# A change to a kernel

A Trainium2 kernel in Tile for eight cores. Each change is traced through the code before it is run; then its result is given, and at the end why.

## The inputs

From the reference program:

~~~python
D_MODEL = 1024
BATCH = 1
SEQ = 1024
DEPTH = 2
GRID_W = 64
CTX_LEN = 256
N_MIXERS = 2
D_RNN = 1024
RG_HEADS = 8
RG_BLOCK = D_RNN // RG_HEADS
RG_CONV = 4
RG_C = 8.0
POOL_WINDOWS = (2, 4, 8, 16)
N_POOL_GROUPS = len(POOL_WINDOWS)
POOL_GROUP = D_MODEL // N_POOL_GROUPS
D_FF = 3 * D_MODEL
FFN_CONV = 3
N_MOD = 6
N_RG_LAYERS = (DEPTH + 1) // 2
N_POOL_LAYERS = DEPTH // 2
EPS = 1e-6
kernel_name = "hybrid_rglru_pool_dit_trunk"
_drawn_inputs = setup_float32
def setup_float32(seed: int = 0) -> dict:
    key = jax.random.key(0)
    ks = iter(jax.random.split(key, 32))
    f32 = jnp.float32
    def nrm(shape, scale):
        return jax.random.normal(next(ks), shape, f32) * scale
    a0 = jax.random.uniform(next(ks), (N_RG_LAYERS, 2, D_RNN), f32, 0.9, 0.999)
    return {
        "x": nrm((BATCH, SEQ, D_MODEL), 1.0),
        "c": nrm((BATCH, D_MODEL), 1.0),
        "ctx": nrm((BATCH, CTX_LEN, D_MODEL), 1.0),
        "c_ctx": nrm((D_MODEL,), 1.0),
        "ada_w": nrm((DEPTH, D_MODEL, N_MOD * D_MODEL), 0.5 * D_MODEL ** -0.5),
        "ada_b": nrm((DEPTH, N_MOD * D_MODEL), 0.01),
        "norm_pre_mix": 1.0 + nrm((DEPTH, D_MODEL), 0.05),
        "norm_post_mix": 1.0 + nrm((DEPTH, D_MODEL), 0.05),
        "norm_pre_ffn": 1.0 + nrm((DEPTH, D_MODEL), 0.05),
        "norm_post_ffn": 1.0 + nrm((DEPTH, D_MODEL), 0.05),
        "rg_w_in": nrm((N_RG_LAYERS, D_MODEL, 2 * D_RNN), D_MODEL ** -0.5),
        "rg_conv_w": nrm((N_RG_LAYERS, RG_CONV, D_RNN), RG_CONV ** -0.5),
        "rg_conv_b": nrm((N_RG_LAYERS, D_RNN), 0.01),
        "rg_gate_a_w": nrm((N_RG_LAYERS, 2, RG_HEADS, RG_BLOCK, RG_BLOCK), RG_BLOCK ** -0.5),
        "rg_gate_a_b": nrm((N_RG_LAYERS, 2, D_RNN), 0.01),
        "rg_gate_x_w": nrm((N_RG_LAYERS, 2, RG_HEADS, RG_BLOCK, RG_BLOCK), RG_BLOCK ** -0.5),
        "rg_gate_x_b": nrm((N_RG_LAYERS, 2, D_RNN), 0.01),
        "rg_lambda": jnp.log(a0) - jnp.log1p(-a0),
        "rg_w_out": nrm((N_RG_LAYERS, D_RNN, D_MODEL), D_RNN ** -0.5),
        "pool_w": nrm((N_POOL_LAYERS, N_POOL_GROUPS, POOL_GROUP, POOL_GROUP), POOL_GROUP ** -0.5),
        "pool_b": nrm((N_POOL_LAYERS, D_MODEL), 0.01),
        "pool_scale": 1.0 + nrm((N_POOL_LAYERS, D_MODEL), 0.1),
        "ffn_w_up": nrm((DEPTH, D_MODEL, 2 * D_FF), D_MODEL ** -0.5),
        "ffn_conv_w": nrm((DEPTH, FFN_CONV, D_FF), FFN_CONV ** -0.5),
        "ffn_conv_b": nrm((DEPTH, D_FF), 0.01),
        "ffn_w_down": nrm((DEPTH, D_FF, D_MODEL), D_FF ** -0.5),
    }
def setup_float32(seed=0):
    import zlib
    import numpy as np
    out = dict(_drawn_inputs(seed))
    spreads = {}
    factors = {'ctx': 4.244,
     'norm_post_mix': 2.679,
     'norm_post_ffn': 2.917,
     'rg_conv_b': 6.093,
     'rg_gate_a_b': 39.289,
     'rg_gate_x_b': 23.543,
     'pool_b': 8.0,
     'ffn_conv_b': 8.0}
    for name, (base, spread) in spreads.items():
        noise = np.random.default_rng([zlib.crc32(name.encode()), seed]).standard_normal(out[name].shape)
        drawn = base * np.exp(spread * noise) if base else spread * noise
        out[name] = __import__('jax').numpy.asarray(drawn.astype(out[name].dtype))
    for name, factor in factors.items():
        out[name] = (out[name] * factor).astype(out[name].dtype)
    return out
def setup_inputs():
    return {k: jnp.asarray(v).astype(jnp.bfloat16) for k, v in setup_float32(0).items()}
~~~

## The kernel

This version passes the check below. Parts that the changes do not touch are left out, as marked.

~~~python
import numpy as np
import concourse.bass as bass
import concourse.tile as tile
from concourse import mybir
from concourse.libnrt import PhysicalAddress, get_dma_mask_from_physical, logical_to_physical_core_id
F32 = mybir.dt.float32
BF = mybir.dt.bfloat16
A = mybir.ActivationFunctionType
OP = mybir.AluOpType
ET = mybir.EngineType
GROUPS = [list(range(8))]
EPS = 1e-6
LNEXP = "natural_log_exp_and_others"
S8 = ("core_a", "core_b", "hbm")
CUT = ((0, 24), (24, 72), (72, 128))
PIECE = ((0, 80), (80, 128))
def input_shard_spec():
    return {
        "x": (None, S8, None),
        "ctx": (None, S8, None),
        "rg_conv_w": (None, None, S8),
        "rg_conv_b": (None, S8),
# ... lines 23 to 34 left out
        def band(n):
            t = np.arange(n)
            lo, hi = np.clip(t - w // 2, 0, n), np.clip(t + w // 2, 0, n)
            s = np.arange(n)[:, None]
            return ((s >= lo[None]) & (s < hi[None])).astype(np.float32), (hi - lo).astype(np.float32)
        br, cr = band(16)
        bc, cc = band(64)
# ... lines 42 to 47 left out
def kernel(tc, ins, outs):
# ... lines 49 to 51 left out
    ins = {k: t[tuple(slice(None) for _ in t.shape)] for k, t in ins.items()}
# ... lines 53 to 58 left out
    pid = nc.sync.partition_id()
    with tc.sbuf_pool(name="persist", bufs=1) as P:
        with tc.manual_schedule(engines={ET.PE, ET.Activation, ET.DVE, ET.Pool, ET.SP}):
            body(tc, nc, ins, out, tabs, pid, P)
def body(tc, nc, ins, out, tabs, pid, P):
    v, act, pe, gp, sp = nc.vector, nc.scalar, nc.tensor, nc.gpsimd, nc.sync
    def after(d, on):
        tc.add_manual_dep(
            d.ins, on.ins.name,
            mybir.DependencyInfo(mybir.DependencyClass.Sync, mybir.DependencyReason.DATA),
            reason="order")
        return d
    def pt(shape, dt, name, **kw):
        return P.tile(shape, dt, name=name, **kw)
    class Exchange:
        def __init__(self, outs_):
            self.outs = outs_
            self.cm = tc.collective(replica_groups=GROUPS, shared_outs=outs_, sems=len(outs_))
        def __enter__(self):
            self.cc = self.cm.__enter__()
            return self
        def __exit__(self, *a):
            return self.cm.__exit__(*a)
        def send(self, i, mine, **kw):
            n = self.cc.remote_dma_broadcast_einops(self.outs[i], mine, remote_sem=self.cc.sems[i], **kw)
            self.cc.wait_inc(self.cc.sems[i], n, acquire=[self.outs[i]])
    GATHER = dict(repeat="R p f -> S p R f")
    A2A = dict(rearrange="R p (S f) -> S p R f")
    ident = pt([128, 128], BF, "ident")
    ones_f = pt([128, 128], F32, "ones_f")
    ones_s = pt([128, 128], BF, "ones_s")
# ... lines 90 to 92 left out
    r0 = pt([16, 128], BF, "r0")
    ra_ = pt([112, 128], BF, "ra_")
    rs_ = pt([11, 128], BF, "rs_")
    rb_ = pt([72, 128], BF, "rb_")
    x_in = pt([128, 1024], BF, "x_in")
    ctx_in = pt([128, 1024], BF, "ctx_in", tag="x2")[0:32, :]
    ada0v = ins["ada_w"][0].rearrange("(k p) n -> p k n", p=128)
    ada1v = ins["ada_w"][1].rearrange("(k p) n -> p k n", p=128)
# ... lines 101 to 103 left out
    adaB = arenaA[:, 2048:6144].rearrange("p (k n) -> p k n", k=8)
    ada1 = pt([128, 8192], BF, "arenaB", tag="wd1")[:, 0:6144].rearrange("p (k n) -> p k n", k=8)
    arenaC = pt([128, 8192], BF, "arenaC", tag="wd2")
    def carve(o, shape):
        n = int(np.prod(shape[1:]))
        t = arenaC[:, o:o + n]
        return t.rearrange("p (k n) -> p k n", k=shape[1]) if len(shape) == 3 else t
    winr = carve(0, [128, 8, 128])
    wing = carve(1024, [128, 8, 128])
    wlr = carve(2048, [128, 8, 128])
    wlg = carve(3072, [128, 8, 128])
    wc = carve(4096, [128, 8, 128])
    gw = pt([128, 4, 128], BF, "gw")
    sp.dma_start(out=x_in[:], in_=ins["x"][0])
    sp.dma_start(out=r0[0:8, :], in_=ins["c"][0].rearrange("(a b) -> a b", b=128))
    sp.dma_start(out=r0[8:16, :], in_=ins["c_ctx"].rearrange("(a b) -> a b", b=128))
    sp.dma_start(out=ra_[0:16, :], in_=ins["norm_pre_mix"].rearrange("l (a b) -> (l a) b", b=128))
    sp.dma_start(out=ra_[16:112, :], in_=ins["ada_b"].rearrange("l (a b) -> (l a) b", b=128))
    sp.dma_start(out=ctx_in, in_=ins["ctx"][0])
    sp.dma_start(out=adaA, in_=ada0v[:, :, bass.ds(pid * 256, 256)])
    sp.dma_start(out=winr, in_=wiv[:, :, bass.ds(pid * 128 + 1024, 128)])
    for o, n, src in (
            (0, 4, ins["rg_conv_w"][0]),
            (4, 1, ins["rg_conv_b"]),
            (5, 2, ins["rg_gate_a_b"][0]),
            (7, 2, ins["rg_gate_x_b"][0]),
            (9, 2, ins["rg_lambda"][0])):
        sp.dma_start(out=rs_[o:o + n, :], in_=src)
    gp.memset(ident[:], 0.0)
    gp.affine_select(out=ident[:], in_=ident[:], compare_op=OP.not_equal, fill=1.0, base=0,
                     pattern=[[-1, 128]], channel_multiplier=1)
    v.memset(mhalf[:], -0.5)
    v.memset(epsc[:], EPS)
    v.memset(ones_f[:], 1.0)
    v.memset(ones_s[:], 1.0)
    wz = pt([128, 512], BF, "wz")
    v.memset(wz[:], 0.0)
    act.activation(junk[:], epsc[:], A.Tanh)
    parA = pt([128, 112], F32, "parA")
    parS = pt([128, 11], F32, "parS")
    parB = pt([128, 72], F32, "parB")
    sil = pt([128, 16], BF, "sil")
# ... lines 146 to 148 left out
    xhat = pt([128, 1024], BF, "xhat")
    xT = [pt([128, 8, b - a], BF, f"xT{c}") for c, (a, b) in enumerate(CUT)]
    xall = [pt([128, 8, 8, b - a], BF, f"xall{c}") for c, (a, b) in enumerate(CUT)]
    resT = pt([128, 8, 128], BF, "resT")
    x1T = pt([128, 8, 128], BF, "x1T")
    x1 = pt([128, 1024], BF, "x1")
    x2 = None
    wup = [pt([128, 8, 1024], BF, "wup0", tag="wup0")[:, :, 0:768], pt([128, 8, 768], BF, "wup1")]
    w_out = pt([128, 8, 1024], BF, "w_out", tag="big16")
    gya = pt([128, 8, 128], BF, "gya")
    mod0 = pt([128, 48, 2], F32, "mod0")
    mod1 = pt([128, 48], F32, "mod1")
    def small(name, n=1, p=128):
        return pt([p, n], F32, name)
    def by_core(t, c):
        return t.rearrange("p (r t) -> p r t", r=8)[:, :, CUT[c][0]:CUT[c][1]]
    def cols(ps, c):
        return ps[:, 0:8 * (CUT[c][1] - CUT[c][0])]
    def cols_r(ps, c):
        return cols(ps, c).rearrange("p (r i) -> p r i", r=8)
    def halves(t):
        return [t[:, 0:512], t[:, 512:1024]]
    def adab(l, o, n):
        return parA[:, 16 + 48 * l + o:16 + 48 * l + o + n]
    def mcols(l, j):
        return mod0[:, 8 * j:8 * j + 8, 0] if l == 0 else mod1[:, 8 * j:8 * j + 8]
    def pool_rstd(parts, n, name):
        m = small(name + "_m", p=n)
        v.tensor_scalar(m[:], parts[0], parts[1], EPS, OP.add, OP.add)
        r = small(name + "_r", p=n)
        gp.tensor_tensor(r[:], m[:], mhalf[0:n, :], OP.pow)
        return r
    def prefetch(func):
        act.activation(junk[:], epsc[:], func)
    def warm(n, ps, on=None):
        for i in range(n):
            m = pe.matmul(ps[:, 0:512], lhsT=ones_s[:], rhs=wz[:], start=True, stop=True)
            if i == 0 and on is not None:
                after(m, on)
    def make_row(name, gate, gain, eng):
        gc = small(name + "_c", 8)
        eng.tensor_tensor(gc[:], gate, gain, OP.mult)
# ... lines 191 to 195 left out
        def spread(h, ps_of):
            ps[h] = ps_of(f"{name}_p{h}")
            pe.matmul(ps[h][:], lhsT=ones_f[:], rhs=d[:, 4 * h:4 * h + 4, :], start=True, stop=True)
        def finish(h):
            act.copy(row[:, 512 * h:512 * h + 512], ps[h][:])
        return row, spread, finish
    def load_up(l, gate):
        wv = ins["ffn_w_up"][l].rearrange("(k p) n -> p k n", p=128)
        for j in range(2):
            for q in range(2):
                d = sp.dma_start(out=wup[l][:, 4 * q:4 * q + 4, 384 * j:384 * j + 384],
                                 in_=wv[:, 4 * q:4 * q + 4, bass.ds(pid * 384 + 3072 * j, 384)])
                after(d, gate)
    def down_pieces(l):
        wv = ins["ffn_w_down"][l].rearrange("(r m p) n -> m p r n", r=8, m=3)
        ts = [pt([128, 8, 1024], BF, f"wd{l}{m}", tag=f"wd{m}") for m in range(3)]
        todo = [(m, q) for m in range(3) for q in range(4)]
        def load(n, gate):
            for _ in range(min(n, len(todo))):
                m, q = todo.pop(0)
                after(sp.dma_start(out=ts[m][:, 2 * q:2 * q + 2, :], in_=wv[m][:, 2 * q:2 * q + 2, :]), gate)
        return ts, load
    def shift_col(l):
        sh = pt([128, 8], BF, f"shf{l}")
        gp.tensor_copy(sh[:], mcols(l, 3))
        return sh
    def up_bias(l, sh, ps):
        for m in range(6):
            for k in range(8):
                pe.matmul(ps[:, m:m + 1], lhsT=wup[l][:, k, 128 * m:128 * m + 128], rhs=sh[:, k:k + 1],
                          start=(k == 0), stop=(k == 7))
        b = small(f"upb{l}", 6)
        return b, lambda eng: (eng.copy if eng is act else eng.tensor_copy)(b[:], ps[:, 0:6])
    def up_fold(l, on_act):
        af = small(f"af{l}", 8)
        v.scalar_tensor_tensor(af[:], mcols(l, 4), 1.0, parB[:, 16 + 8 * l:24 + 8 * l], OP.add, OP.mult)
        for k in range(8):
            w = wup[l][:, k, :]
            if k in on_act:
                act.activation(w, w, A.Copy, scale=af[:, k:k + 1])
            else:
                v.tensor_scalar(w, w, af[:, k:k + 1], None, OP.mult)
    with tc.sbuf_pool(name="rg", bufs=1) as B, tc.psum_pool(name="smps", bufs=2) as SM:
        def bt(shape, dt, name, **kw):
            return B.tile(shape, dt, name=name, **kw)
        def sm(shape, dt, name):
            return SM.tile(shape, dt, name=name, tag="sm")
        flat = lambda t: t[:].rearrange("p r k i -> p r (k i)")
        gA = bt([128, 8, 4], F32, "gA")
        call = bt([128, 8, 8, 32], BF, "call")
        ex = Exchange([gA[:]] + [flat(xall[c]) for c in range(3)] + [flat(call)])
        ex.__enter__()
        p0 = sm([128, 16], BF, "p0")
        pe.transpose(p0[:], r0[:], ident[0:16, 0:16])
        th0 = bt([128, 16], F32, "th0")
        s0 = [small(f"x0s{h}") for h in range(2)]
        act.activation(sq[:], x_in[:, 0:512], A.Square, scale=1.0 / 32.0, accum_out=s0[0][:])
        sqd = bt([128, 512], BF, "sqd")
        v.scalar_tensor_tensor(sqd[:], x_in[:, 512:1024], 1.0 / 1024.0, x_in[:, 512:1024], OP.mult, OP.mult,
                               accum_out=s0[1][:])
        act.activation(th0[:], p0[:], A.Tanh, scale=0.5)
        rx = pool_rstd([s0[0][:], s0[1][:]], 128, "x0")
        th1 = bt([128, 16], F32, "th1")
        v.tensor_scalar(th1[:], th0[:], 0.5, 0.5, OP.mult, OP.add)
        v.tensor_tensor(sil[:], th1[:], p0[:], OP.mult)
        zpool = tc.psum_pool(name="zps", bufs=1)
        Z = zpool.__enter__()
        def zt(name, n=512):
            return Z.tile([128, 512], F32, name=name)[:, 0:n]
        v.tensor_scalar(xhat[:, 0:512], x_in[:, 0:512], rx[:], None, OP.mult)
        act.activation(xhat[:, 512:1024], x_in[:, 512:1024], A.Copy, scale=rx[:])
        xp = sm([128, 8, 128], BF, "xp")
        for fb in range(8):
            pe.transpose(xp[:, fb, :], xhat[:, 128 * fb:128 * fb + 128], ident[:])
        v.tensor_copy(xT[2][:], xp[:, :, slice(*CUT[2])])
        mps = sm([128, 2, 2], F32, "mpsA")
        for i in range(2):
            for k in range(8):
                pe.matmul(mps[:, i, :], lhsT=adaA[:, k, 128 * i:128 * i + 128], rhs=silv[:, k, :],
                          start=(k == 0), stop=(k == 7))
        mA = bt([128, 4], F32, "mA")
        v.tensor_copy(mA[:], mps[:].rearrange("p i s -> p (i s)"))
        act.copy(xT[1][:], xp[:, :, slice(*CUT[1])])
        v.tensor_copy(xT[0][:], xp[:, :, slice(*CUT[0])])
        ex.send(0, mA[:], **GATHER)
        for c in (2, 1, 0):
            ex.send(1 + c, xT[c][:].rearrange("p k i -> p (k i)"), **GATHER)
        sc0 = [small(f"c0s{h}", p=32) for h in range(2)]
        for h in range(2):
            act.activation((sq, sqb)[h][0:32, :], ctx_in[:, 512 * h:512 * h + 512], A.Square, scale=1.0 / 32.0,
                           accum_out=sc0[h][:])
        rcx = pool_rstd([sc0[0][:], sc0[1][:]], 32, "c0")
        p1 = sm([128, 112], BF, "p1")
        wps = zt("wps")
        pe.transpose(p1[:], ra_[:], ident[0:112, 0:112])
        v.tensor_copy(parA[:], p1[:])
        warm(6, wps)
        spl = bt([128, 2], F32, "spl")
        rl = bt([128, 1027], BF, "rl")
        rc = bt([128, 259], BF, "rc")
        v.tensor_tensor(mod0[:, 0:16, :], gA[:].rearrange("p r (i s) -> p (r i) s", s=2),
                        adab(0, 0, 16).unsqueeze(2).to_broadcast([128, 16, 2]), OP.add)
        acol = bt([128, 2, 8], F32, "acol")
        shb = bt([128, 2, 8], BF, "shb")
        v.scalar_tensor_tensor(acol[:, 0], mod0[:, 8:16, 0], 1.0, parA[:, 0:8], OP.add, OP.mult)
        for k in range(8):
            v.tensor_scalar(wlr[:, k, :], winr[:, k, :], acol[:, 0, k:k + 1], None, OP.mult)
        for s in range(2):
            v.tensor_copy(shb[:, s], mod0[:, 0:8, s])
        chat = bt([32, 1024], BF, "chat")
        v.tensor_scalar(chat[:], ctx_in[:], rcx[:], None, OP.mult)
        v.scalar_tensor_tensor(acol[:, 1], mod0[:, 8:16, 1], 1.0, parA[:, 0:8], OP.add, OP.mult)
        cps = sm([128, 8, 32], BF, "cps")
        cT = bt([128, 8, 32], BF, "cT")
        recA = zt("recA")
        rec = [recA, zt("rec1"), zt("rec2"), recA[:, 256:512]]
        rlv = rl[:, 2:1026]
        pb = sm([128, 4], F32, "pb")
        zb = bt([128, 4], F32, "zb")
        def z_mm(c):
            for k in range(8):
                z = pe.matmul(cols(rec[c], c), lhsT=wlr[:, k, :], rhs=xall[c][:, :, k, :],
                              start=(k == 0), stop=(k == 7))
            return z
        def z_out(c):
            act.activation(by_core(rlv, c), cols_r(rec[c], c), A.Identity, bias=zb[:, 0:1])
        z_mm(2)
        for s in range(2):
            for k in range(8):
                pe.matmul(pb[:, s:s + 1], lhsT=winr[:, k, :], rhs=shb[:, s, k:k + 1], start=(k == 0), stop=(k == 7))
        for fb in range(8):
            pe.transpose(cps[:, fb, :], chat[:, 128 * fb:128 * fb + 128], ident[0:32, 0:32])
        p2 = sm([128, 11], BF, "p2")
        pe.transpose(p2[:], rs_[:], ident[0:11, 0:11])
        v.tensor_copy(zb[:, 0:2], pb[:, 0:2])
        v.tensor_copy(cT[:], cps[:])
        v.tensor_copy(parS[:], p2[:])
        ex.send(4, cT[:].rearrange("p k i -> p (k i)"), **GATHER)
        ex.__exit__(None, None, None)
        for k in range(8):
            v.tensor_scalar(wc[:, k, :], winr[:, k, :], acol[:, 1, k:k + 1], None, OP.mult)
        cl = bt([128, 2], F32, "cl")
        cln = bt([128, 2], F32, "cln")
        hb = bt([128, 4], F32, "hb")
        v.tensor_scalar(hb[:], parS[:, 5:9], 0.5, None, OP.mult)
        dg = bt([128, 4, 128], BF, "dg")
        for k in range(4):
            v.tensor_scalar(dg[:, k, :], ident[:], parS[:, k:k + 1], None, OP.mult)
        for t, n in ((rl, 1027), (rc, 259)):
            v.memset(t[:, 0:2], 0.0)
            v.memset(t[:, n - 1:n], 0.0)
        z_out(2)
        act.activation(spl[:], parS[:, 9:11], A.Softplus, scale=-1.0)
        prefetch(A.Tanh)
        v.tensor_scalar(cl[:], spl[:], 4.0, None, OP.mult)
        v.tensor_scalar(cln[:], spl[:], -4.0, None, OP.mult)
        z = z_mm(1)
        for d in range(2):
            for j, key in enumerate(("rg_gate_a_w", "rg_gate_x_w")):
                after(sp.dma_start(out=gw[:, 2 * d + j, :], in_=ins[key][0, d, 0]), z)
        z_out(1)
        z_mm(0)
        z_out(0)
        for k in range(8):
            z = pe.matmul(rec[3], lhsT=wc[:, k, :], rhs=call[:, :, k, :], start=(k == 0), stop=(k == 7))
        v.tensor_scalar(rc[:, 2:258], rec[3], zb[:, 1:2], None, OP.add)
        after(sp.dma_start(out=adaB, in_=ada0v[:, :, bass.ds(pid * 512 + 2048, 512)]), z)
        after(sp.dma_start(out=wing, in_=wiv[:, :, bass.ds(pid * 128, 128)]), z)
        for o, n, src in (
                (0, 16, ins["norm_post_mix"].rearrange("l (a b) -> (l a) b", b=128)),
# ... lines 366 to 368 left out
                (66, 6, ins["ffn_conv_b"].rearrange("l (m b) -> (l m) b", b=128))):
            after(sp.dma_start(out=rb_[o:o + n, :], in_=src), z)
        load_up(0, z)
        cv = [zt("cv0"), zt("cv1"), rec[1][:, 0:256]]
        ub = bt([128, 1536], BF, "ub")
        cb = parS[:, 4:5]
        for n in range(2):
            for k in range(4):
# ... lines 377 to 386 left out
        PS = gpool.__enter__()
        def gate_mm(d, which):
            ps = PS.tile([128, 1536], F32, name=f"gt{d}{which}", tag="big")
            base = 0 if d == 0 else 256
            cuts = (0, 512, 1024, 1280)
            for a, b in zip(cuts, cuts[1:]):
                pe.matmul(ps[:, a:b], lhsT=gw[:, 2 * d + which, :], rhs=ub[:, base + a:base + b],
                          start=True, stop=True)
            return ps
        def gate_act(ps, d, which):
            th = bt([128, 1280], BF if which else F32, f"th{d}{which}", tag=f"thi{d}" if which else "thr")
            act.activation(th[:], ps[:, 0:1280], A.Tanh, scale=0.5, bias=hb[:, 2 * which + d:2 * which + d + 1])
            return th
        def exp_a(d, thr):
            a = bt([128, 1280], F32, f"a{d}")
            act.activation(a[:], thr[:], A.Exp, scale=cln[:, d:d + 1], bias=cln[:, d:d + 1])
            return a
        def tanh_t(d, thr):
            t = bt([128, 1280], BF, f"t{d}")
            act.activation(t[:], thr[:], A.Tanh, scale=cl[:, d:d + 1], bias=cl[:, d:d + 1])
            return t
        def w_of(d, thi):
            w = bt([128, 1280], BF, f"w{d}")
            v.scalar_tensor_tensor(w[:], thi[:], 1.0, ub[:, 256 * d:256 * d + 1280], OP.add, OP.mult)
            return w
        def q_of(d, a, eng):
            q = bt([128, 1280], BF, f"q{d}", tag="q")
            eng.tensor_tensor(q[:], a[:], a[:], OP.mult)
            return q
        def v_of(d, q, t):
            v.scalar_tensor_tensor(t[:], q[:], 1.0, t[:], OP.add, OP.mult)
            return t
# ... lines 419 to 421 left out
        a0 = exp_a(0, thr0)
        q0 = q_of(0, a0, gp)
        thi0 = gate_act(g01, 0, 1)
        w0 = w_of(0, thi0)
        for k in range(8):
            v.tensor_scalar(wlg[:, k, :], wing[:, k, :], acol[:, 0, k:k + 1], None, OP.mult)
        g10 = gate_mm(1, 0)
        g11 = gate_mm(1, 1)
# ... lines 430 to 440 left out
        mB = bt([128, 4], F32, "mB")
        mpsB = sm([128, 4], F32, "mpsB")
        for i in range(4):
            for k in range(8):
                zB = pe.matmul(mpsB[:, i:i + 1], lhsT=adaB[:, k, 128 * i:128 * i + 128], rhs=sil[:, k:k + 1],
                               start=(k == 0), stop=(k == 7))
        gB = bt([128, 8, 4], F32, "gB")
        gM1 = bt([128, 8, 6], F32, "gM1")
        ex = Exchange([gB[:], gM1[:], gya[:]])
        ex.__enter__()
        act.copy(mB[:], mpsB[:])
        ex.send(0, mB[:], **GATHER)
        wov = ins["rg_w_out"][0].rearrange("(k p) n -> p k n", p=128)
        for q in range(2):
            after(sp.dma_start(out=ada1[:, 4 * q:4 * q + 4], in_=ada1v[:, 4 * q:4 * q + 4, bass.ds(pid * 768, 768)]), zB)
        for q in range(4):
            after(sp.dma_start(out=w_out[:, 2 * q:2 * q + 2, :], in_=wov[:, 2 * q:2 * q + 2, :]), zB)
        gpt = PS.tile([128, 1536], F32, name="gps", tag="big")
        gps = [gpt[:, 512 * c:512 * c + 512] for c in range(3)]
        for c in range(3):
            for k in range(8):
                pe.matmul(cols(gps[c], c), lhsT=wlg[:, k, :], rhs=xall[c][:, :, k, :], start=(k == 0), stop=(k == 7))
        xrp = sm([128, 8, 128], BF, "xrp")
        for fb in range(8):
            pe.transpose(xrp[:, fb, :], x_in[:, 128 * fb:128 * fb + 128], ident[:])
        pB = sm([128, 72], BF, "pB")
        pe.transpose(pB[:], rb_[:], ident[0:72, 0:72])
        mm1 = bt([128, 6], F32, "mm1")
        mps1 = PS.tile([128, 512], F32, name="mps1", tag="big")
        for i in range(6):
            for k in range(8):
                pe.matmul(mps1[:, i:i + 1], lhsT=ada1[:, k, 128 * i:128 * i + 128], rhs=sil[:, k:k + 1],
                          start=(k == 0), stop=(k == 7))
        half = 640
        def mul_w(d, lo, hi, b, w, eng=v):
            eng.tensor_tensor(b[:, lo:hi], b[:, lo:hi], w[:, lo:hi], OP.mult)
        def scan_part(d, lo, hi, b, h, a, first):
            if d == 0:
                init = 0.0 if first else h[:, lo - 1:lo]
                return v.tensor_tensor_scan(h[:, lo:hi], a[:, lo:hi], b[:, lo:hi], init, OP.mult, OP.add)
            init = 0.0 if first else h[:, hi:hi + 1]
            s = slice(hi - 1, lo - 1 if lo else None, -1)
            return v.tensor_tensor_scan(h[:, s], a[:, s], b[:, s], init, OP.mult, OP.add)
        m0, m1 = (bt([128, 1280], BF, f"m{d}") for d in range(2))
        h0, h1 = (bt([128, 1280], BF, f"h{d}") for d in range(2))
        act.activation(m0[:, 0:half], v0[:, 0:half], A.Sqrt, scale=0.25)
        act.activation(m1[:, half:1280], v1[:, half:1280], A.Sqrt, scale=0.25)
        act.activation(m0[:, half:1280], v0[:, half:1280], A.Sqrt, scale=0.25)
        act.activation(m1[:, 0:half], v1[:, 0:half], A.Sqrt, scale=0.25)
        v.tensor_copy(zb[:, 2:3], pb[:, 2:3])
        act.copy(parB[:], pB[:])
        act.copy(mm1[:], mps1[:, 0:6])
        mul_w(0, 0, half, m0, w0)
        scan_part(0, 0, half, m0, h0, a0, True)
        mul_w(1, half, 1280, m1, w1, gp)
        mul_w(0, half, 1280, m0, w0)
        scan_part(0, half, 1280, m0, h0, a0, False)
        mul_w(1, 0, half, m1, w1, gp)
        ex.send(1, mm1[:], **GATHER)
        gg = bt([128, 1024], BF, "gg")
        for c in range(3):
            act.activation(by_core(gg[:], c), cols_r(gps[c], c), A.Gelu_apprx_tanh, bias=zb[:, 2:3])
        act.copy(resT[:], xrp[:])
        gp.tensor_tensor(mod0[:, 16:48, 0], gB[:].rearrange("p r i -> p (r i)"), adab(0, 16, 32), OP.add)
        ubias0, upb0 = up_bias(0, shift_col(0), sm([128, 512], F32, "ub0"))
        upb0(act)
        Gf, Gf_spread, Gf_done = make_row("Gf0", mcols(0, 5), parB[:, 32:40], gp)
        for h in range(2):
            Gf_spread(h, lambda n: sm([128, 512], F32, n))
        wps = PS.tile([128, 1536], F32, name="wps2", tag="big")
        warm(2, wps)
        scan_part(1, half, 1280, m1, h1, a1, True)
        ysum = bt([128, 1024], BF, "ysum")
        gy = bt([128, 1024], BF, "gy")
        def out_part(lo, hi):
            v.tensor_tensor(ysum[:, lo:hi], h0[:, 256 + lo:256 + hi], h1[:, lo:hi], OP.add)
            v.tensor_tensor(gy[:, lo:hi], ysum[:, lo:hi], gg[:, lo:hi], OP.mult)
# ... lines 518 to 531 left out
    with tc.sbuf_pool(name="ffn", bufs=1, reuse_waits="tile") as C, \
            tc.psum_pool(name="fps", bufs=1, reuse_waits="tile") as PS:
        def ct(shape, dt, name, **kw):
            return C.tile(shape, dt, name=name, **kw)
        def ps_up(name, shape=(128, 512), dt=F32):
            return PS.tile(list(shape), dt, name=name, tag="up", bufs=6)
        def ps_y(name, shape=(128, 512)):
            return [PS.tile(list(shape), F32, name=f"{name}{h}", tag="y", bufs=2) for h in range(2)]
        def stage_feat(name, mm, gcol, xres, xnew, loads, fill):
            ns = [b - a for a, b in CUT]
            y = [PS.tile([128, 8, ns[h]], F32, name=f"{name}y{h}", tag="y", bufs=2) if h < 2
# ... lines 543 to 549 left out
            def tmp(key, h):
                t[h][key] = ct([128, 8, ns[h]], BF, f"{name}{key}{h}", tag=f"st{key}{h}")
                return t[h][key]
            def mms(h, fbs):
                for fb in fbs:
                    mm(y[h], fb, *CUT[h])
            def mean(h, i, key):
                if msp[h][i] is None:
                    msp[h][i] = ps_up(f"{name}ms{h}{i}", (128, ns[h]))
                for fb in range(8):
                    pe.matmul(msp[h][i][:], lhsT=ones_s[:], rhs=t[h][key][:, fb, :], start=(fb == 0), stop=(fb == 7))
            def rs(h, i):
                l = ct([128, 64], F32, f"{name}l{h}{i}", tag=f"stl{h}{i}")[:, 0:ns[h]]
                act.activation(l, msp[h][i][:], A.Ln, bias=epsc[:])
                r = ct([128, 64], BF, f"{name}r{h}{i}", tag=f"str{h}{i}")[:, 0:ns[h]]
                act.activation(r, l, A.Exp, scale=-0.5)
                return r.unsqueeze(1).to_broadcast([128, 8, ns[h]])
            def square(key, h, src):
                return act.activation(tmp(key, h)[:], src, A.Square, scale=1.0 / 32.0)
            def gain(h):
                return v.tensor_tensor(tmp("yg", h)[:], y[h][:], gcol[:].unsqueeze(2).to_broadcast([128, 8, ns[h]]),
                                       OP.mult)
            def combine(h, r):
                tt = tmp("t", h)
                v.tensor_tensor(tt[:], t[h]["yg"][:], r, OP.mult)
                v.tensor_tensor(xnew[:, :, hs[h]], tt[:], xres[:, :, hs[h]], OP.add)
            def send(h, r):
                v.tensor_tensor(xT[h][:], xnew[:, :, hs[h]], r, OP.mult)
                ex.send(h, xT[h][:].rearrange("p k i -> p (k i)"), **GATHER)
# ... lines 579 to 602 left out
            def step0():
                mean(2, 0, "sa")
                combine(2, rs(2, 0))
            def step1():
                square("sb", 2, xnew[:, :, hs[2]])
            def step2():
                mean(2, 1, "sb")
                send(2, rs(2, 1))
                ex.__exit__(None, None, None)
            return [step0, step1, None, step2]
        def to_tokens(src, dst, name):
            ps = ps_up(name, (128, 1024), BF)
            for fb in range(8):
                pe.transpose(ps[:, 128 * fb:128 * fb + 128], src[:, fb, :], ident[:])
            act.copy(dst[:], ps[:])
        def ffn(l, wd, load_wd, ubias, name, steps):
# ... lines 619 to 624 left out
            def up(j, c, nload):
                ps = ps_up(f"{name}up{j}{c}")
                for k in range(8):
                    i = pe.matmul(cols(ps, c), lhsT=wf[:, k, 128 * j:128 * j + 128], rhs=xall[c][:, :, k, :],
                                  start=(k == 0), stop=(k == 7))
                load_wd(nload, i)
                return ps
            def evac(ps, j, c):
                dst = ub[j][:, 1:1025] if j < 3 else vb[j - 3][:]
                act.activation(by_core(dst, c), cols_r(ps, c), A.Identity, bias=ubias[:, j:j + 1])
            def cw(k, m):
                o = 48 + 9 * l + 3 * k + m
                return parB[:, o:o + 1]
# ... lines 638 to 651 left out
            def gelu(m, c1):
                g = ct([128, 1024], BF, f"{name}g{m}", tag="g", bufs=2)
                act.activation(g[:], c1[:], A.Gelu_apprx_tanh)
                gl[m] = g
            def glu(m, ex):
                a = ct([128, 1024], BF, f"{name}a{m}", tag="a", bufs=2)
                v.tensor_tensor(a[:], gl[m][:], vb[m][:], OP.mult)
                ex.send(m, a[:], **A2A)
# ... lines 660 to 686 left out
        def down_tok(rv, wd, name):
            y = ps_y(name + "y")
            for m in range(3):
                for h in range(2):
                    for r in range(8):
                        i = pe.matmul(y[h][:], lhsT=rv[m][:, r, :], rhs=wd[m][:, r, 512 * h:512 * h + 512],
                                      start=(m == 0 and r == 0), stop=(m == 2 and r == 7))
                        if m == 0 and h == 0 and r == 0:
                            first = i
            return y, first
        gate1 = []
        def mm_out(y, fb, lo, hi):
            for r in range(8):
                gate1.append(pe.matmul(y[:, fb, :], lhsT=w_out[:, r, 128 * fb:128 * fb + 128],
                                       rhs=gya[:, r, lo:hi], start=(r == 0), stop=(r == 7)))
        wd0, load_wd0 = down_pieces(0)
        steps = stage_feat("T1", mm_out, gm, resT, x1T, lambda: load_wd0(2, gate1[0]), lambda: None)
        def step4():
            to_tokens(x1T, x1, "x1p")
# ... lines 706 to 711 left out
        Q = pt([128, 8, 1024], BF, "Q", tag="big16")
# ... lines 713 to 717 left out
        after(sp.dma_start(out=onehot[:], in_=tabs["oh"][bass.ds(pid, 1)].to_broadcast([128, 8])), first)
        ic = pt([128, 1024], F32, "ic", tag="rowdiag")
        after(sp.dma_start(out=ic[:], in_=tabs["ic"][bass.ds(grp, 1)].to_broadcast([128, 1024])), first)
        amod = small("amod", 8)
        v.scalar_tensor_tensor(amod[:], mcols(1, 1), 1.0, parA[:, 8:16], OP.add, OP.mult)
        wps = ps_up("wps4")
# ... lines 724 to 735 left out
        def rstd(name, src, bias):
            r = small(name)
            act.activation(r[:], src, A.Ln, bias=bias)
            act.activation(r[:], r[:], A.Exp, scale=-0.5)
            return r
# ... lines 741 to 744 left out
        v.tensor_tensor(halves(x2)[0], t0[:], halves(x1)[0], OP.add)
        act.activation(sqb[:], halves(x2)[1], A.Square, scale=1.0 / 32.0, accum_out=sx[1][:])
        v.scalar_tensor_tensor(sq[:], halves(x2)[0], 1.0 / 1024.0, halves(x2)[0], OP.mult, OP.mult,
                               accum_out=sx[0][:])
# ... lines 749 to 751 left out
        v.tensor_scalar(xhat[:, 0:768], x2[:, 0:768], r2[:], None, OP.mult)
        act.activation(xhat[:, 768:1024], x2[:, 768:1024], A.Copy, scale=r2[:])
        xr = ct([128, 8, 128], BF, "xr")
        pr = ct([128, 8, 128], BF, "pr")
        pT = ct([128, 1024], BF, "pT")
        with Exchange([xr[:], pr[:]]) as ex:
            ex.send(0, xhat[:], **A2A)
            x2p = ps_up("x2p", (128, 8, 128), BF)
            for fb in range(8):
                pe.transpose(x2p[:, fb, :], x2[:, 128 * fb:128 * fb + 128], ident[:])
            act.copy(resT[:], x2p[:])
            warm(6, wps)
            upb1(v)
            ohm = ct([128, 8], F32, "ohm")
# ... lines 766 to 769 left out
            v.tensor_tensor(gm1[:], mcols(1, 2), parB[:, 8:16], OP.mult)
            wd1, load_wd1 = down_pieces(1)
            pw = ct([128, 8, 256], BF, "pw")
            psc = ct([128, 1024], BF, "psc")
            pbr = ct([1, 1024], BF, "pbr")
            up_fold(1, (6, 7))
            for n, (lo, hi) in enumerate(((0, 512), (512, 896), (896, 1024))):
                ps = ps_up(f"pq{n}")[:, 0:hi - lo]
                for s in range(8):
                    i = pe.matmul(ps, lhsT=xr[:, s, :], rhs=Q[:, s, lo:hi], start=(s == 0), stop=(s == 7))
                    if n == 0 and s == 0:
                        after(sp.dma_start(out=pw[:], in_=ins["pool_w"][0].rearrange("g (k p) n -> p (g k) n", p=128)), i)
                        after(sp.dma_start(out=psc[:], in_=ins["pool_scale"].to_broadcast([128, 1024])), i)
                        after(sp.dma_start(out=pbr[:], in_=ins["pool_b"]), i)
                v.scalar_tensor_tensor(pT[:, lo:hi], ps, asel[:], ic[:, lo:hi], OP.mult, OP.mult)
            ex.send(1, pT[:], **A2A)
            wps = ps_up("wps5")
            warm(7, wps)
            pws = ct([128, 8, 256], BF, "pws")
            v.tensor_tensor(pws[:].rearrange("p (g k) n -> p g k n", k=2), pw[:].rearrange("p (g k) n -> p g k n", k=2),
                            psc[:].rearrange("p (g n) -> p g n", g=4).unsqueeze(2).to_broadcast([128, 4, 2, 256]), OP.mult)
            v.tensor_tensor(pbs[0:1, :], pbr[:], psc[0:1, :], OP.mult)
        gate3 = []
        def mm_pool(y, fb, lo, hi):
            pe.matmul(y[:, fb, :], lhsT=pbs[:, 128 * fb:128 * fb + 128], rhs=ones_s[:, lo:hi], start=True, stop=False)
            for k in range(2):
                b = 2 * (fb // 2) + k
                gate3.append(pe.matmul(y[:, fb, :], lhsT=pws[:, b, 128 * (fb % 2):128 * (fb % 2) + 128],
                                       rhs=pr[:, b, lo:hi], start=False, stop=(k == 1)))
        steps = stage_feat("T3", mm_pool, gm1, resT, x1T, lambda: load_wd1(2, gate3[0]),
                           lambda: warm(5, ps_up("wps6")))
        ev = [pt([128, 8, 1024], BF, "ev0", tag="big16"), pt([128, 8, 1024], BF, "ev1", tag="wup0")]
        xres = (x1, x2)
        def step4():
            for h, (lo, hi) in enumerate(PIECE):
                gp.memset(ev[h][0:hi - lo], 0.0)
                ps = ps_up(f"x3p{h}", (128, 1024), BF)
                for fb in range(8):
                    pe.transpose(ps[0:hi - lo, 128 * fb:128 * fb + 128], x1T[:, fb, lo:hi], ident[:])
                act.copy(xres[h][0:hi - lo, :], ps[0:hi - lo, :])
        steps.append(step4)
        rv = ffn(1, wd1, load_wd1, ub1, "f1", steps)
        gm3 = small("gm3", 8)
        v.tensor_tensor(gm3[:], mcols(1, 5), parB[:, 40:48], OP.mult)
        np_ = [hi - lo for lo, hi in PIECE]
        y = [[t[:, 0:4 * np_[0]].rearrange("p (k i) -> p k i", k=4) for t in ps_y("y4")],
             [ps_up(f"y4b{g}")[:, 0:4 * np_[1]].rearrange("p (k i) -> p k i", k=4) for g in range(2)]]
        ms = [ps_up(f"ms4{h}", (128, 1)) for h in range(2)]
        xop = [[ps_up(f"xo0{g}", (128, 512), BF) for g in range(2)], None]
        def clear(h):
            for g in range(2):
                pe.matmul(y[h][g].rearrange("p k i -> p (k i)"), lhsT=wz[:, 0:128], rhs=wz[:, 0:4 * np_[h]],
                          start=True, stop=False)
        def down(h, m, fbs):
            for fb in fbs:
                for r in range(8):
                    pe.matmul(y[h][fb // 4][:, fb % 4, :], lhsT=wd1[m][:, r, 128 * fb:128 * fb + 128],
                              rhs=rv[m][:, r, slice(*PIECE[h])], start=False,
                              stop=(m == 2 and fb % 4 == 3 and r == 7))
        def head(h):
            n = 8 * np_[h]
            fold = lambda t: t[:, 0:n].rearrange("p (k i) -> p k i", k=8)
            sa = fold(ct([128, 1024], BF, f"T4sa{h}", tag="c1", bufs=2))
            yg_ = fold(ct([128, 1024], BF, f"T4yg{h}", tag="g", bufs=2))
            def gain(g):
                return v.tensor_tensor(yg_[:, 4 * g:4 * g + 4], y[h][g],
                                       gm3[:, 4 * g:4 * g + 4].unsqueeze(2).to_broadcast([128, 4, np_[h]]), OP.mult)
            def square(g):
                return act.activation(sa[:, 4 * g:4 * g + 4], y[h][g], A.Square, scale=1.0 / 32.0)
            s0 = square(0)
            g1 = gain(1)
            after(square(1), g1)
            after(gain(0), s0)
            return sa, yg_
        def finish(h, sa, yg_):
            n = np_[h]
            if xop[h] is None:
                xop[h] = [PS.tile([128, 512], BF, name=f"xo{h}{g}", tag="y", bufs=2) for g in range(2)]
            for fb in range(8):
                pe.matmul(ms[h][0:n, :], lhsT=sa[:, fb, :], rhs=ones_s[:, 0:1], start=(fb == 0), stop=(fb == 7))
            for g in (1, 0):
                for k in range(4):
                    pe.transpose(xop[h][g][0:n, 128 * k:128 * k + 128], yg_[:, 4 * g + k, :], ident[:])
            r = small(f"T4r{h}")[0:n, :]
            act.activation(r, ms[h][0:n, :], A.Ln, bias=epsc[0:n, :])
            act.activation(r, r, A.Exp, scale=-0.5)
            xo = ct([128, 1024], BF, f"T4x{h}", tag=f"vb{h}")[0:n, :]
            xr_ = halves(xres[h][0:n, :])
            t1 = ct([128, 512], BF, f"T4t{h}", tag="T2t")[0:n, :]
            act.activation(t1, xop[h][1][0:n, :], A.Copy, scale=r)
            v.scalar_tensor_tensor(halves(xo)[0], xop[h][0][0:n, :], r, xr_[0], OP.mult, OP.add)
            v.tensor_tensor(halves(xo)[1], t1, xr_[1], OP.add)
            return xo
        clear(0)
        clear(1)
# ... lines 865 to 867 left out
        down(1, 0, range(6))
        xo = [finish(0, *part)]
        down(1, 0, range(6, 8))
        down(1, 1, range(8))
        down(1, 2, range(8))
        xo.append(finish(1, *head(1)))
        dst = [ev[h][0:np_[h]] for h in range(2)]
        with tc.collective(replica_groups=GROUPS, shared_outs=dst, sems=2) as cc:
            for arm in tc.SwitchCoreId([ET.Pool], n=256):
                rank = arm.logical % 8
                phys = [logical_to_physical_core_id(arm.logical - rank + q, arm.node_id_4, trn_type="TRN2")
                        for q in range(8)]
                mask = [get_dma_mask_from_physical(p, phys[0]) for p in phys]
                to = PhysicalAddress.from_phys(phys[0])
                for h in range(2):
                    cc.remote_dma(dst[h][:, rank], xo[h], remote_sem=cc.sems[h], pid=to.pnc,
                                  routing_id=to.rid, dma_engine_mask=mask[rank])
                    if rank == 0:
                        cc.wait_inc(cc.sems[h], sum(bin(m).count("1") for m in mask), acquire=[dst[h]])
            ov = out[0].rearrange("(r t) n -> t r n", r=8)
            for h in range(2):
                sp.dma_start(out=ov[slice(*PIECE[h])], in_=dst[h])
~~~

## The check

Each version is built for the chip and then run in the instruction-level simulator with its race detector on. The run must end, and the outputs must be finite and agree with the reference within bounds. A version can fail by a data race, a semaphore race, a deadlock, NaN or inf, wrong values, a read of memory that it has not written, or a refusal by the build. The simulator fills memory that was never written with NaN and refuses most reads of bytes that still belong to an earlier tile. Tile gives a tile its slot at its first write; tiles of one tag take their slots in the order in which the code first writes them, while other ready work may be reordered; a deadlock over slots is found when the kernel is built.

## Change 1, to the kernel above

~~~diff
--- before.py
+++ after.py
@@ -114,11 +114,11 @@
     wlg = carve(3072, [128, 8, 128])
     wc = carve(4096, [128, 8, 128])
     gw = pt([128, 4, 128], BF, "gw")
+    gp.dma_start(out=ra_[16:112, :], in_=ins["ada_b"].rearrange("l (a b) -> (l a) b", b=128))
+    gp.dma_start(out=ra_[0:16, :], in_=ins["norm_pre_mix"].rearrange("l (a b) -> (l a) b", b=128))
     sp.dma_start(out=x_in[:], in_=ins["x"][0])
     sp.dma_start(out=r0[0:8, :], in_=ins["c"][0].rearrange("(a b) -> a b", b=128))
     sp.dma_start(out=r0[8:16, :], in_=ins["c_ctx"].rearrange("(a b) -> a b", b=128))
-    sp.dma_start(out=ra_[0:16, :], in_=ins["norm_pre_mix"].rearrange("l (a b) -> (l a) b", b=128))
-    sp.dma_start(out=ra_[16:112, :], in_=ins["ada_b"].rearrange("l (a b) -> (l a) b", b=128))
     sp.dma_start(out=ctx_in, in_=ins["ctx"][0])
     sp.dma_start(out=adaA, in_=ada0v[:, :, bass.ds(pid * 256, 256)])
     sp.dma_start(out=winr, in_=wiv[:, :, bass.ds(pid * 128 + 1024, 128)])
@@ -285,11 +285,14 @@
             act.activation((sq, sqb)[h][0:32, :], ctx_in[:, 512 * h:512 * h + 512], A.Square, scale=1.0 / 32.0,
                            accum_out=sc0[h][:])
         rcx = pool_rstd([sc0[0][:], sc0[1][:]], 32, "c0")
-        p1 = sm([128, 112], BF, "p1")
+        p1 = sm([128, 123], BF, "p1")
         wps = zt("wps")
-        pe.transpose(p1[:], ra_[:], ident[0:112, 0:112])
-        v.tensor_copy(parA[:], p1[:])
-        warm(6, wps)
+        pe.transpose(p1[:, 0:112], ra_[:], ident[0:112, 0:112])
+        v.tensor_copy(parA[:], p1[:, 0:112])
+        warm(4, wps)
+        pe.transpose(p1[:, 112:123], rs_[:], ident[0:11, 0:11])
+        chat = bt([32, 1024], BF, "chat")
+        act.activation(chat[:], ctx_in[:], A.Copy, scale=rcx[:])
         spl = bt([128, 2], F32, "spl")
         rl = bt([128, 1027], BF, "rl")
         rc = bt([128, 259], BF, "rc")
@@ -302,11 +305,16 @@
             v.tensor_scalar(wlr[:, k, :], winr[:, k, :], acol[:, 0, k:k + 1], None, OP.mult)
         for s in range(2):
             v.tensor_copy(shb[:, s], mod0[:, 0:8, s])
-        chat = bt([32, 1024], BF, "chat")
-        v.tensor_scalar(chat[:], ctx_in[:], rcx[:], None, OP.mult)
+        v.tensor_copy(parS[:], p1[:, 112:123])
+        act.activation(spl[:], parS[:, 9:11], A.Softplus, scale=-1.0)
+        prefetch(A.Tanh)
         v.scalar_tensor_tensor(acol[:, 1], mod0[:, 8:16, 1], 1.0, parA[:, 0:8], OP.add, OP.mult)
         cps = sm([128, 8, 32], BF, "cps")
         cT = bt([128, 8, 32], BF, "cT")
+        for fb in range(8):
+            pe.transpose(cps[:, fb, :], chat[:, 128 * fb:128 * fb + 128], ident[0:32, 0:32])
+        v.tensor_copy(cT[:], cps[:])
+        ex.send(4, cT[:].rearrange("p k i -> p (k i)"), **GATHER)
         recA = zt("recA")
         rec = [recA, zt("rec1"), zt("rec2"), recA[:, 256:512]]
         rlv = rl[:, 2:1026]
@@ -323,14 +331,7 @@
         for s in range(2):
             for k in range(8):
                 pe.matmul(pb[:, s:s + 1], lhsT=winr[:, k, :], rhs=shb[:, s, k:k + 1], start=(k == 0), stop=(k == 7))
-        for fb in range(8):
-            pe.transpose(cps[:, fb, :], chat[:, 128 * fb:128 * fb + 128], ident[0:32, 0:32])
-        p2 = sm([128, 11], BF, "p2")
-        pe.transpose(p2[:], rs_[:], ident[0:11, 0:11])
         v.tensor_copy(zb[:, 0:2], pb[:, 0:2])
-        v.tensor_copy(cT[:], cps[:])
-        v.tensor_copy(parS[:], p2[:])
-        ex.send(4, cT[:].rearrange("p k i -> p (k i)"), **GATHER)
         ex.__exit__(None, None, None)
         for k in range(8):
             v.tensor_scalar(wc[:, k, :], winr[:, k, :], acol[:, 1, k:k + 1], None, OP.mult)
@@ -345,8 +346,6 @@
             v.memset(t[:, 0:2], 0.0)
             v.memset(t[:, n - 1:n], 0.0)
         z_out(2)
-        act.activation(spl[:], parS[:, 9:11], A.Softplus, scale=-1.0)
-        prefetch(A.Tanh)
         v.tensor_scalar(cl[:], spl[:], 4.0, None, OP.mult)
         v.tensor_scalar(cln[:], spl[:], -4.0, None, OP.mult)
         z = z_mm(1)
@@ -453,13 +452,13 @@
         wov = ins["rg_w_out"][0].rearrange("(k p) n -> p k n", p=128)
         for q in range(2):
             after(sp.dma_start(out=ada1[:, 4 * q:4 * q + 4], in_=ada1v[:, 4 * q:4 * q + 4, bass.ds(pid * 768, 768)]), zB)
-        for q in range(4):
-            after(sp.dma_start(out=w_out[:, 2 * q:2 * q + 2, :], in_=wov[:, 2 * q:2 * q + 2, :]), zB)
         gpt = PS.tile([128, 1536], F32, name="gps", tag="big")
         gps = [gpt[:, 512 * c:512 * c + 512] for c in range(3)]
         for c in range(3):
             for k in range(8):
-                pe.matmul(cols(gps[c], c), lhsT=wlg[:, k, :], rhs=xall[c][:, :, k, :], start=(k == 0), stop=(k == 7))
+                zg = pe.matmul(cols(gps[c], c), lhsT=wlg[:, k, :], rhs=xall[c][:, :, k, :], start=(k == 0), stop=(k == 7))
+        for q in range(4):
+            after(sp.dma_start(out=w_out[:, 2 * q:2 * q + 2, :], in_=wov[:, 2 * q:2 * q + 2, :]), zg)
         xrp = sm([128, 8, 128], BF, "xrp")
         for fb in range(8):
             pe.transpose(xrp[:, fb, :], x_in[:, 128 * fb:128 * fb + 128], ident[:])
@@ -798,7 +797,7 @@
                                        rhs=pr[:, b, lo:hi], start=False, stop=(k == 1)))
         steps = stage_feat("T3", mm_pool, gm1, resT, x1T, lambda: load_wd1(2, gate3[0]),
                            lambda: warm(5, ps_up("wps6")))
-        ev = [pt([128, 8, 1024], BF, "ev0", tag="big16"), pt([128, 8, 1024], BF, "ev1", tag="wup0")]
+        ev = [pt([128, 8, 1024], BF, "ev0", tag="big16")[:, 0:7], pt([128, 8, 1024], BF, "ev1", tag="wup0")[:, 0:7]]
         xres = (x1, x2)
         def step4():
             for h, (lo, hi) in enumerate(PIECE):
@@ -812,34 +811,33 @@
         gm3 = small("gm3", 8)
         v.tensor_tensor(gm3[:], mcols(1, 5), parB[:, 40:48], OP.mult)
         np_ = [hi - lo for lo, hi in PIECE]
-        y = [[t[:, 0:4 * np_[0]].rearrange("p (k i) -> p k i", k=4) for t in ps_y("y4")],
-             [ps_up(f"y4b{g}")[:, 0:4 * np_[1]].rearrange("p (k i) -> p k i", k=4) for g in range(2)]]
+        FBS = (slice(0, 6), slice(6, 8))
+        y = [[t[:, 0:w * np_[h]].rearrange("p (k i) -> p k i", k=w) for t, w in zip(ts, (6, 2))]
+             for h, ts in enumerate((ps_y("y4"), [ps_up(f"y4b{g}") for g in range(2)]))]
         ms = [ps_up(f"ms4{h}", (128, 1)) for h in range(2)]
         xop = [[ps_up(f"xo0{g}", (128, 512), BF) for g in range(2)], None]
         def clear(h):
             for g in range(2):
-                pe.matmul(y[h][g].rearrange("p k i -> p (k i)"), lhsT=wz[:, 0:128], rhs=wz[:, 0:4 * np_[h]],
-                          start=True, stop=False)
+                pe.matmul(y[h][g].rearrange("p k i -> p (k i)"), lhsT=wz[:, 0:128],
+                          rhs=wz[:, 0:(6, 2)[g] * np_[h]], start=True, stop=False)
         def down(h, m, fbs):
             for fb in fbs:
                 for r in range(8):
-                    pe.matmul(y[h][fb // 4][:, fb % 4, :], lhsT=wd1[m][:, r, 128 * fb:128 * fb + 128],
+                    pe.matmul(y[h][fb // 6][:, fb % 6, :], lhsT=wd1[m][:, r, 128 * fb:128 * fb + 128],
                               rhs=rv[m][:, r, slice(*PIECE[h])], start=False,
-                              stop=(m == 2 and fb % 4 == 3 and r == 7))
+                              stop=(m == 2 and fb in (5, 7) and r == 7))
         def head(h):
             n = 8 * np_[h]
             fold = lambda t: t[:, 0:n].rearrange("p (k i) -> p k i", k=8)
             sa = fold(ct([128, 1024], BF, f"T4sa{h}", tag="c1", bufs=2))
             yg_ = fold(ct([128, 1024], BF, f"T4yg{h}", tag="g", bufs=2))
             def gain(g):
-                return v.tensor_tensor(yg_[:, 4 * g:4 * g + 4], y[h][g],
-                                       gm3[:, 4 * g:4 * g + 4].unsqueeze(2).to_broadcast([128, 4, np_[h]]), OP.mult)
+                return v.tensor_tensor(yg_[:, FBS[g]], y[h][g],
+                                       gm3[:, FBS[g]].unsqueeze(2).to_broadcast([128, (6, 2)[g], np_[h]]), OP.mult)
             def square(g):
-                return act.activation(sa[:, 4 * g:4 * g + 4], y[h][g], A.Square, scale=1.0 / 32.0)
-            s0 = square(0)
-            g1 = gain(1)
-            after(square(1), g1)
-            after(gain(0), s0)
+                return act.activation(sa[:, FBS[g]], y[h][g], A.Square, scale=1.0 / 32.0)
+            for g in range(2):
+                after(gain(g), square(g))
             return sa, yg_
         def finish(h, sa, yg_):
             n = np_[h]
@@ -847,7 +845,7 @@
                 xop[h] = [PS.tile([128, 512], BF, name=f"xo{h}{g}", tag="y", bufs=2) for g in range(2)]
             for fb in range(8):
                 pe.matmul(ms[h][0:n, :], lhsT=sa[:, fb, :], rhs=ones_s[:, 0:1], start=(fb == 0), stop=(fb == 7))
-            for g in (1, 0):
+            for g in (0, 1):
                 for k in range(4):
                     pe.transpose(xop[h][g][0:n, 128 * k:128 * k + 128], yg_[:, 4 * g + k, :], ident[:])
             r = small(f"T4r{h}")[0:n, :]
@@ -880,10 +878,13 @@
                 mask = [get_dma_mask_from_physical(p, phys[0]) for p in phys]
                 to = PhysicalAddress.from_phys(phys[0])
                 for h in range(2):
-                    cc.remote_dma(dst[h][:, rank], xo[h], remote_sem=cc.sems[h], pid=to.pnc,
-                                  routing_id=to.rid, dma_engine_mask=mask[rank])
-                    if rank == 0:
-                        cc.wait_inc(cc.sems[h], sum(bin(m).count("1") for m in mask), acquire=[dst[h]])
+                    if rank:
+                        cc.remote_dma(dst[h][:, rank - 1], xo[h], remote_sem=cc.sems[h], pid=to.pnc,
+                                      routing_id=to.rid, dma_engine_mask=mask[rank])
+                    else:
+                        cc.wait_inc(cc.sems[h], sum(bin(m).count("1") for m in mask[1:]), acquire=[dst[h]])
             ov = out[0].rearrange("(r t) n -> t r n", r=8)
             for h in range(2):
-                sp.dma_start(out=ov[slice(*PIECE[h])], in_=dst[h])
+                sp.dma_start(out=ov[slice(*PIECE[h]), 0], in_=xo[h])
+            for h in range(2):
+                sp.dma_start(out=ov[slice(*PIECE[h]), 1:8], in_=dst[h])
~~~

### Trace

1. The diff, hunk by hunk.
 - Loads of `ra_` move from `sp` to the head of the `gp` queue.
 - `p1` grows from 112 to 123 columns and takes the `rs_` transpose; `warm` drops to 4; `chat` moves to ACT.
 - `parS`, `spl`, the Tanh prefetch, the `cps` transposes, the `cT` copy and send 4 move before `z_mm(2)`; `p2` goes.
 - The `w_out` loads wait on `zg` instead of `zB`.
 - `ev` becomes 7 wide.
 - `y` is split 6/2 instead of 4/4; `clear`, `down`, `head` and the transpose order in `finish` follow.
 - Rank 0 stops sending to itself; its rows go from `xo` straight to `out`.

2. `ra_` on Pool. The two writes cover partitions 16:112 and 0:16, together all 112 rows that `pe.transpose(p1[:, 0:112], ra_[:], ...)` reads. No cast and no transpose occurs, so either queue may carry them. The transpose waits on both as tile dependencies. Nothing else wrote `ra_`.

3. `p1`. 123 bf16 columns are 246 bytes, inside one bank. The second transpose starts at byte 224, a multiple of 4. Eleven 2-byte elements are an odd count, and the Trainium skill's PSUM page says the half-word after the last is then zeroed: that is column 123, outside the tile and read by nobody. The transposes overwrite, so clearing the bank's bits costs nothing. Does PE write `p1` while DVE copies columns 0:112? Tile orders a PE write after an earlier DVE read in the same bank, so the transpose follows `v.tensor_copy(parA[:], p1[:, 0:112])`.

4. Slots of tag `sm`, two banks. First writes are `p0`, `xp`, `mpsA`, `p1`, `cps`, `pb`. `p0` is freed by `th0` and `sil`; `mpsA` takes its bank. `mpsA` is freed by the `mA` copy; `p1` takes its bank. `cps` takes `xp`'s bank after the three `xT` copies. `pb` needs `p1` freed, by `v.tensor_copy(parS[:], p1[:, 112:123])`. That copy needs the second transpose, which sits on PE before `pb`'s matmuls. `pb` then lives until `zb[:, 2:3]`, with `cps`'s bank left to rotate, as one bank rotated beside `pb` before.

5. Is there a queue cycle there? PE: transpose of `ra_`, 4 warm matmuls, transpose of `rs_`, `cps` transposes (need `chat`), `z_mm(2)` (needs `wlr`), `pb`. DVE: `parA`, `mod0` (needs gather 0), `acol`, `wlr`, `shb`, `parS`, `acol` 1, `cT`, `zb`. ACT: `chat` (needs `rcx`, issued earlier on Pool), Softplus (needs `parS`), prefetch, later `z_out(2)` (needs `zb`). Send 0 comes from `mA`, before all of this, on every core. Every wait points backwards, so the graph drains.

6. New operands. `act.activation(chat[:], ctx_in[:], A.Copy, scale=rcx[:])` has 32 partitions in input, scale and output; `ctx_in` is loaded by SP. `spl` is allocated before Softplus and read later by `cl` and `cln`. After the prefetch, ACT runs `z_out` with Identity, a filler function, so the Tanh set need not change.

7. `w_out`. The DMAs follow the `ada1` loads on SP and wait for `zg`, the last of 24 matmuls. Those need `wlg` (from `wing`, loaded long before), `xall` and a `big` slot; none needs an SP transfer issued after `w_out`. `mps1` needs `ada1`, which is ahead in the queue. `mm_out` reads `w_out` under a tile dependency.

8. `y`. h = 0: 6·80 = 480 and 2·80 = 160 fp32 columns; h = 1: 288 and 96; all at most 512. `fb // 6` gives 0 for 0 to 5 and 1 for 6, 7; `fb % 6` gives 0..5, then 0, 1. `clear` writes the same widths from `wz`, 512 columns wide, with `start=True`, setting the bits of every column on all 128 partitions; later matmuls use `start=False` and add. `stop` comes at `fb` 5 and 7 of m = 2, once per bank. `gm3` slices 0:6 and 6:8 broadcast to [128, 6, n] and [128, 2, n].

9. `after(gain(g), square(g))`. Python evaluates `gain(g)` first, so the DVE read is traced before the ACT read, and the manual edge makes the earlier-traced gain wait on the later-traced square. Does that close a cycle? ACT order is `square(0)`, `square(1)`; DVE order is `gain(0)`, `gain(1)`. By queues, `gain(0)` waits on `square(0)`, which waits only on PE. No cycle arises from these edges. A cycle would need an automatic edge from gain to square, that is, read after read in one bank. Tile's per-instruction hook records RAW, WAR and WAW, none of which two reads form. Its bank rule, however, speaks of any same-bank pair of two engines; read that way, `square(0)` waits for `gain(0)` and the build would deadlock. The replaced code's explicit edges for the two readers would be redundant under that reading; but `xp` is read by DVE and ACT with no explicit edge, which speaks the other way. The printed lines do not settle it; the place remains the main risk.

10. With the manual edge alone, the collision is avoided: ACT reads bank g first, then DVE; meanwhile `square(1)` reads the other bank while `gain(0)` runs on bank 0.

11. `finish`. Transposes of group g read `yg_[:, 4g + k]`; group 1 holds blocks 4 to 7, written by both gains, and all of `yg_` is a tracked tile. The swap to (0, 1) changes order only. `ms` sums 8 blocks of `sa`, all written by the two squares.

12. The end. `ev[h]` is [128, 7, 1024]; the memset covers 0:80 or 0:48 of all 7, so other cores read initialised data. Ranks 1..7 write index 0..6 through `rank - 1`. Rank 0 waits for the popcounts of `mask[1:]`, precisely the seven senders left. Each sender uses `mask[rank]`, so no increment is missing or spare. `ov[slice, 0]` is [80, 1024] or [48, 1024], matching `xo[h]`; `ov[slice, 1:8]` matches `dst[h]`. The two regions are disjoint, and r = 1 + (rank − 1) puts each rank's rows in place. Non-zero ranks now write their `xo` where zeros went; how outputs of other cores are judged is not printed, though only rank 0 ever held the whole result.

13. Weighing. Slots, bank widths, bits, semaphore counts and output indices close. The riskiest access is the pair of reads of `y[h][g]`, held by `after(gain(g), square(g))`, where a forward-pointing edge could meet an automatic one and deadlock. As RAW, WAR and WAW alone give no opposite edge, a pass is the likelier forecast, with a build-time deadlock the main alternative.

Verdict before the run: it passes the check (chance of passing: 62 in 100).

### Result

The version deadlocked.

~~~text
concourse.bass_interp.DeadlockException: Deadlock detected!
Core 0, ins I-2225, InstTensorTensor from kernel.py::835 deadlocked waiting for instruction I-2226, InstActivation from kernel.py::838 to complete in instruction I-2225
Core 0, ins I-2226, InstActivation from kernel.py::838 deadlocked waiting for instruction I-2225, InstTensorTensor from kernel.py::835 to complete in instruction I-2226
Core 0, ins I-2227, InstTensorTensor from kernel.py::835 deadlocked waiting for instruction I-2228, InstActivation from kernel.py::838 to complete in instruction I-2227
Core 0, ins I-2227, InstTensorTensor from kernel.py::835 deadlocked waiting for instruction I-2225, InstTensorTensor from kernel.py::835 to start in instruction I-2227
Core 0, ins I-2228, InstActivation from kernel.py::838 deadlocked waiting for instruction I-2227, InstTensorTensor from kernel.py::835 to complete in instruction I-2228
Core 0, ins I-2228, InstActivation from kernel.py::838 deadlocked waiting for instruction I-2226, InstActivation from kernel.py::838 to start in instruction I-2228
Core 0, ins I-2277, InstMatmult from kernel.py::847 deadlocked waiting for instruction I-2226, InstActivation from kernel.py::838 to complete in instruction I-2277
Core 0, ins I-2278, InstMatmult from kernel.py::847 deadlocked waiting for instruction I-2226, InstActivation from kernel.py::838 to complete in instruction I-2278
Core 0, ins I-2278, InstMatmult from kernel.py::847 deadlocked waiting for instruction I-2277, InstMatmult from kernel.py::847 to start in instruction I-2278
Core 0, ins I-2279, InstMatmult from kernel.py::847 dead
~~~

## Trying a fix

Step 9 named this cycle as the alternative: I-2225, `gain(0)`, waits for I-2226, `square(0)`, by `after`; I-2226 waits back under the same-bank rule. I-2227 and I-2228 repeat it. The cut message shows matmuls behind it. The repair traces each square before its gain.

~~~diff
--- before.py
+++ after.py
@@ -838,5 +838,6 @@
                 return act.activation(sa[:, FBS[g]], y[h][g], A.Square, scale=1.0 / 32.0)
             for g in range(2):
-                after(gain(g), square(g))
+                s = square(g)
+                after(gain(g), s)
             return sa, yg_
         def finish(h, sa, yg_):
~~~

With `square(g)` traced first, the bank rule and the manual edge both make `gain(g)` wait for `square(g)`, so the pair has no return edge. ACT and DVE still take the banks in the order 0, 1, and no tile or byte is added. The remaining risk is a second fault that the deadlock hid, in the moved `sm` tiles or in the seven-sender ending; the counts there agree, so a pass is likely. Chance of passing: 87 in 100.

The patched version was refused by the build.

~~~text
ValueError: After the barrier signal I-2477 (kernel.py:874), a core can reach the end of the program without waiting for the barrier (by arm 4 of any switch_core_id). On that path, issue one of the tc.collective's transfers or signals, or call its wait_entry_barrier.
~~~

### A second try, on top of the first

The deadlock is no longer reported, and another fault that it hid now shows: the build refuses a barrier path. Entering the last `tc.collective` signals its barrier (I-2477, line 874). In an arm with nonzero `rank`, `cc.remote_dma` waits for it. Change 1 put the sends under `if rank:`, so a rank 0 arm holds only `cc.wait_inc`, which declares a count and executes nothing. After the join come only local `sp.dma_start` calls. Arm 4 is thus likely one whose `arm.logical` is a multiple of 8. Each path needs one transfer, signal or barrier wait. Calling `cc.wait_entry_barrier` on `dst` in the rank 0 arm supplies it without restoring the self-send, the eighth slot of `ev` or its count. The earlier exchanges send on every core.

~~~diff
--- before.py
+++ after.py
@@ -879,4 +879,6 @@
                 mask = [get_dma_mask_from_physical(p, phys[0]) for p in phys]
                 to = PhysicalAddress.from_phys(phys[0])
+                if rank == 0:
+                    cc.wait_entry_barrier(synchronizes=dst)
                 for h in range(2):
                     if rank:
~~~

Rank 0 arms now wait for the barrier and the other arms meet it through their transfers, so no path should skip it. All cores signal on entry, before the switch, so the wait should drain. The seven senders and the popcounts of `mask[1:]` stay matched. The main risk is the meaning of `synchronizes`, here taken as the buffers ordered by the barrier, which no printed line shows; a hidden race in the ending is a smaller one. Chance of passing: 70 in 100.

The patched version passed the check.

The run confirms both hunks together: the cycle is gone and the barrier refusal too; it was not run on a chip. The run of the first try had shown the reorder enough against the cycle. The patch cures both faults and keeps the seven-sender ending; rank 0 only waits for the entry barrier, as its self-send did. The kept `after(gain(g), s)` repeats the automatic edge. What `synchronizes` orders stays unproven. The last patch adds its call only to the rank 0 arms and the refusal that named arm 4 is gone, so arm 4 was one of them.

## Why change 1 failed

Tile serializes any two engines' accesses to one PSUM bank within a tensor, reads included, in the order in which they are traced. The Trainium skill's PSUM page gives the motive: two engines reading one bank × quadrant at the same time collide. No line of the changed `head` asks a square to wait for a gain, so that half of the cycle is the automatic edge.

The old kernel bound `s0` before `after(gain(0), s0)` and `g1` before `after(square(1), g1)`, so each manual edge pointed the way the automatic one already did.

The second rule comes from the build: after a collective's barrier signal, the path to the end of the program by each arm of a `switch_core_id` has to wait for the barrier, through a transfer, a signal or `wait_entry_barrier`. Before the change the unconditional `cc.remote_dma`, rank 0's send to itself included, met that rule in every arm.

On a chip. The build stops while the instructions are being ordered, so no program exists and nothing reaches a chip.

The trace in hindsight. Step 9 stood on the fault. It noted that "Python evaluates `gain(g)` first", named the condition for a cycle, and then leaned on "RAW, WAR and WAW, none of which two reads form", although the rule it quoted next speaks of any same-bank pair of two engines. Its statement that `square(0)` "waits only on PE" is false: the message shows it waiting for the gain.

The counter-evidence was weak. `xp` is read by DVE and ACT with no manual edge, which is what automatic serialization allows; without that edge the two readers could collide.

Step 10 reasons from "the manual edge alone"; with the automatic edge present neither instruction can start. Step 13's pass rested on step 9's choice; its alternative, a build-time deadlock, was right.

Step 12 counted increments and senders correctly but did not ask what else rank 0's removed send had supplied. It was the transfer that made rank 0's arm wait for the entry barrier, so the version held a second fault behind the deadlock.

To carry over. When a manual dependency is written as a call whose arguments create the instructions, write down the order in which they are traced: an edge that makes the earlier one wait for the later one closes a cycle if Tile already orders the pair as traced, and it does so for two engines on one PSUM bank within a tensor even when both only read. When a core's last transfer in a collective is removed, check that its path still waits for the entry barrier.
